# A change to a kernel

A Trainium2 kernel in raw Bass. Each change is traced through the code before it is run; then its result is given, and at the end why.

## The inputs

From the reference program:

~~~python
D_MODEL = 1024
BATCH = 1
SEQ = 512
DEPTH = 1
DEC_BATCH = 1
DEC_SEQ = 64
PAST_LEN = 512
CHUNK = 64
Q_BLOCK = 128
EPS = 1e-6
R_HEADS = 4
R_DK = 128
R_DV = 2 * R_DK
ROPE_BASE = 10000.0
D_HEADS = 4
D_DH = 128
D_DV = 2 * D_DH
R_QK_W = R_HEADS * R_DK
R_V_W = R_HEADS * R_DV
D_QK_W = D_HEADS * 2 * D_DH
D_V_W = D_HEADS * D_DV
SPLITS = (R_QK_W, R_QK_W, R_V_W, R_V_W, D_QK_W, D_QK_W, D_V_W, D_MODEL, D_MODEL)
SPLIT_POINTS = tuple(int(s) for s in np.cumsum(SPLITS)[:-1])
IN_W = int(sum(SPLITS))
N_GROUPS = 4
EXP_PER_GROUP = 4
N_EXPERTS = N_GROUPS * EXP_PER_GROUP
TOP_K = 2
D_FF = 512
kernel_name = "hybrid_retention_diffattn_hmoe_stream_step"
F32 = jnp.float32
_drawn_inputs = setup_inputs
def setup_inputs(seed: int = 0) -> dict:
    key = jax.random.key(seed)
    ks = jax.random.split(key, 32)
    nrm = lambda k, shape, scale: jax.random.normal(k, shape, F32) * scale
    gain = lambda k, shape: 1.0 + 0.02 * jax.random.normal(k, shape, F32)
    L = DEPTH
    return {
        "x_prompt": nrm(ks[0], (BATCH, SEQ, D_MODEL), 1.0),
        "x_sample": nrm(ks[1], (DEC_BATCH, DEC_SEQ, D_MODEL), 1.0),
        "cache_k": nrm(ks[2], (L, DEC_BATCH, PAST_LEN, D_HEADS, 2 * D_DH), 1.0),
        "cache_v": nrm(ks[3], (L, DEC_BATCH, PAST_LEN, D_HEADS, D_DV), 1.0),
        "state_ret": nrm(ks[4], (L, DEC_BATCH, R_HEADS, R_DK, R_DV), 1.0),
        "g_mix": gain(ks[5], (L, D_MODEL)),
        "w_in": nrm(ks[6], (L, D_MODEL, IN_W), D_MODEL ** -0.5),
        "g_q": gain(ks[7], (L, D_DH)),
        "g_k": gain(ks[8], (L, D_DH)),
        "lambda_q1": nrm(ks[9], (L, D_DH), 0.1),
        "lambda_k1": nrm(ks[10], (L, D_DH), 0.1),
        "lambda_q2": nrm(ks[11], (L, D_DH), 0.1),
        "lambda_k2": nrm(ks[12], (L, D_DH), 0.1),
        "g_ret": gain(ks[13], (L, R_DV)),
        "w_ret_o": nrm(ks[14], (L, R_V_W, D_MODEL), R_V_W ** -0.5),
        "g_sub": gain(ks[15], (L, D_DV)),
        "w_diff_o": nrm(ks[16], (L, D_V_W, D_MODEL), D_V_W ** -0.5),
        "w_out": nrm(ks[17], (L, D_MODEL, D_MODEL), D_MODEL ** -0.5),
        "g_ffn": gain(ks[18], (L, D_MODEL)),
        "w_group": nrm(ks[19], (L, D_MODEL, N_GROUPS), D_MODEL ** -0.5),
        "b_group": nrm(ks[20], (L, N_GROUPS), 0.01),
        "w_expert": nrm(ks[21], (L, D_MODEL, N_EXPERTS), D_MODEL ** -0.5),
        "b_expert": nrm(ks[22], (L, N_EXPERTS), 0.01),
        "w_gate": nrm(ks[23], (L, N_EXPERTS, D_MODEL, D_FF), D_MODEL ** -0.5),
        "w_up": nrm(ks[24], (L, N_EXPERTS, D_MODEL, D_FF), D_MODEL ** -0.5),
        "w_down": nrm(ks[25], (L, N_EXPERTS, D_FF, D_MODEL), D_FF ** -0.5),
    }
def setup_inputs(seed=0):
    import zlib
    import numpy as np
    out = dict(_drawn_inputs(seed))
    spreads = {}
    factors = {'g_k': 2.703,
     'g_ret': 2.899,
     'g_sub': 7.526,
     'b_group': 18.273,
     'b_expert': 16.227,
     'g_ffn': 3.097}
    for name, (base, spread) in spreads.items():
        noise = np.random.default_rng([zlib.crc32(name.encode()), seed]).standard_normal(out[name].shape)
        drawn = base * np.exp(spread * noise) if base else spread * noise
        out[name] = __import__('jax').numpy.asarray(drawn.astype(out[name].dtype))
    for name, factor in factors.items():
        out[name] = (out[name] * factor).astype(out[name].dtype)
    return out
~~~

## The kernel

This version passes the check below. Parts that the changes do not touch are left out, as marked.

~~~python
import math
import numpy as np
import concourse.bass as bass
from concourse import mybir
P = 128
D_MODEL = 1024
PROMPT = 512
SAMPLE = 64
PAST = 512
CHUNK = 64
TT = 5
PT = PROMPT // P
# ... lines 13 to 19 left out
KC = D_MODEL // P
COLS = 512
# ... lines 22 to 24 left out
XW = D_MODEL + 32
# ... lines 26 to 30 left out
BLK = 2048
WR = 4
RAW, SPL = 12, 8
IN_CHUNKS = IN_W // COLS
OUT_CHUNKS = 3 * D_MODEL // COLS
CHUNKS = IN_CHUNKS + OUT_CHUNKS
PURE = 8
BPC = D_MODEL * COLS // P // BLK
N0 = CHUNKS * BPC
# ... lines 40 to 45 left out
BLOCK = 32
STRIPS = P // BLOCK
TURNED = 16 * STRIPS * TT
# ... lines 49 to 53 left out
SECTION = [("k", 4096, 0), ("k", 4608, 512), ("q", 3072, 0), ("q", 3584, 512), ("rq", 0, 0), ("rk", 512, 0),
           ("v", 5120, 0), ("v", 5632, 512), ("rv", 1024, 0), ("rv", 1536, 512), ("gd", 7168, 0), ("gd", 7680, 512),
           ("rg", 2048, 0), ("rg", 2560, 512), ("gr", 6144, 0), ("gr", 6656, 512)]
DVE_CHUNKS = [c for c, (kind, _, _) in enumerate(SECTION) if kind in ("k", "q", "rq", "rk")]
GAMMA = [1.0 - 2.0 ** (-5.0 - h) for h in range(H)]
def shape_constants():
# ... lines 60 to 67 left out
    empty[:, :, D_MODEL] = SINK + np.arange(2 * P).reshape(2, P)
# ... lines 69 to 76 left out
    for h, g in enumerate(GAMMA):
# ... lines 78 to 88 left out
        self.eng, self.sem, self.n, self.base = eng, sem, 0, 0
# ... lines 90 to 93 left out
def build(nc, a, o):
# ... lines 95 to 112 left out
    fold = after("fold", [SAMPLE, COLS], f32)
# ... lines 114 to 135 left out
    X = end[0]
    stage_at = [X + 10240, X + 20480, X]
    stage = [at(f"stage{i}", [P, TT, COLS], f32, stage_at[i]) for i in range(3)]
    ring = stage[2]
    x_tok = at("x_tok", [P, TT, D_MODEL], f32, X + 30720)
    xT = at("xT", [P, KC, REAL], f32, X + 10240)
    warm = at("warm", [P, COLS], bf16, X + 51200)
    gmix_col = at("gmix_col", [P, KC], f32, X + 59392)
    sq_x = at("sq_x", [P, D_MODEL], f32, X + 98304)
    rot = at("rot", [P, 4, TT, DK // 2], f32, X + 77312)
    rot_tmp = after("rot_tmp", [P, 4, H, DK // 2], f32)
    sq_tmp = after("sq_tmp", [P, COLS], f32)
    od = at("od", [P, TT, D_MODEL], f32, X + 10240)
    turned = [at("turned0", [P, TT, COLS], f32, X + 30720), at("turned1", [P, TT, COLS], f32, X + 58880)]
# ... lines 150 to 179 left out
    ro = at("ro", [P, TT, D_MODEL], f32, X + 77312)
    gate_at = [X + 45056, X + 58880, X, X + 30720, X + 98304]
    gate = [at(f"gate{i}", [P, TT, COLS], f32, gate_at[i]) for i in range(5)]
    res0 = [at("res00", [P, COLS], f32, X + 53248), at("res01", [P, COLS], f32, X + 67072)]
    gffn = at("gffn", [P, D_MODEL], f32, X + 40960)
    md, x2 = od, ro
    od_turned = [at("od_turned0", [P, D_MODEL], f32, X + 98304), at("od_turned1", [P, D_MODEL], f32, X + 102400)]
    ro_turned = [at("ro_turned0", [P, D_MODEL], f32, X + 69120), at("ro_turned1", [P, D_MODEL], f32, X + 73216)]
# ... lines 188 to 211 left out
    raw_x = [at(f"raw_x{i}", [P, BLK], f32, at_) for i, at_ in enumerate(extra_at)]
    lo_x = [at(f"lo_x{i}", [P, BLK], f32r, at_) for i, at_ in enumerate(extra_at)]
# ... lines 214 to 226 left out
    y_exp0, y_exp1 = at("y_exp0", [P, D_MODEL], f32, X + 53248), at("y_exp1", [P, D_MODEL], f32, S_AT + 32768)
    y_exp = (y_exp0, y_exp1)
    rows_a = at("rows_a", [P, D_MODEL], f32, X + 93696)
# ... lines 230 to 237 left out
    ps = nc.alloc_psum_tensor("ps", [P, 8, COLS], f32)
# ... lines 239 to 241 left out
    zT = {"k": scratch("zT_k", D_MODEL, ROWS), "q": scratch("zT_q", D_MODEL, ROWS),
          "rq": scratch("zT_rq", COLS, ROWS), "rk": scratch("zT_rk", COLS, ROWS)}
    z = {"rk": scratch("z_rk", ROWS, COLS),
         "rv": scratch("z_rv", ROWS, D_MODEL), "rg": scratch("z_rg", ROWS, D_MODEL),
         "gr": scratch("z_gr", ROWS, D_MODEL), "gd": scratch("z_gd", ROWS, D_MODEL),
         "k": o["k_new"], "v": o["v_new"]}
    src_T = [None] + [scratch(f"src_T{s}", TT * D_MODEL, P) for s in (1, 2, 3)]
    x_slots = scratch("x_slots", PAD + 2 * P, XW)
    y_dram = o["y"]
    def tiles(ap, c0, c1, t0=0, t1=TT):
        return ap[t0 * P:t1 * P, c0:c1].rearrange("(t p) c -> p t c", p=P)
    def sem(name):
        return nc.alloc_semaphore(name)
    raw_full = [sem(f"raw_full{s}") for s in range(RAW)]
    hi_ready, lo_ready, blocks_used = sem("hi_ready"), sem("lo_ready"), sem("blocks_used")
    gmix_in, ident_in, gen_in, x_scaled = sem("gmix_in"), sem("ident_in"), sem("gen_in"), sem("x_scaled")
    raw_early, hi_early, lo_early = [sem(f"raw_early{i}") for i in range(3)], sem("hi_early"), sem("lo_early")
# ... lines 259 to 265 stand in the diff
    fold_ready, folded = sem("fold_ready"), sem("folded")
    z_ready, z_evacuated, z_staged = sem("z_ready"), sem("z_evacuated"), sem("z_staged")
    stage_stored = [sem(f"stage_stored{i}") for i in range(3)]
    ring_stored = [sem(f"ring_stored{t}") for t in range(TT)]
    z_turned, turned_stored = sem("z_turned"), [sem("turned_stored0"), sem("turned_stored1")]
    kq_in, lam_loaded = [sem("kq_in0"), sem("kq_in1")], sem("lam_loaded")
    v_in, vc_in = [sem("v_in0"), sem("v_in1")], sem("vc_in")
    vhi_ready, vlo_ready, mix_low = sem("vhi_ready"), sem("vlo_ready"), sem("mix_low")
    tr_ready, tr_evacuated = sem("tr_ready"), sem("tr_evacuated")
    lam_dots, lam_exps = sem("lam_dots"), sem("lam_exps")
    scores_ready, max_ready, exp_ready = sem("scores_ready"), sem("max_ready"), sem("exp_ready")
    mix_ready = sem("mix_ready")
    av_ready, o_squared, o_copied = sem("av_ready"), sem("o_squared"), sem("o_copied")
    rqk_in = [sem("rqk_in0"), sem("rqk_in1")]
    rv_in = [sem("rv_in0"), sem("rv_in1")]
    st_loaded = sem("st_loaded")
    s_ready, s_decayed, kw_ready, qint_ready = sem("s_ready"), sem("s_decayed"), sem("kw_ready"), sem("qint_ready")
# ... lines 283 to 289 stand in the diff
    wrs_ready, x2_squared, x2_rooted = sem("wrs_ready"), sem("x2_squared"), sem("x2_rooted")
    y_init, slots_empty = sem("y_init"), sem("slots_empty")
    logits_ready, top_ready, exps_ready = sem("logits_ready"), sem("top_ready"), sem("exps_ready")
    sel_ready, pos_ready, npass_ready = sem("sel_ready"), sem("pos_ready"), sem("npass_ready")
    row_ready, dispatched, meta_ready = sem("row_ready"), sem("dispatched"), sem("meta_ready")
    x_loaded = [sem("x_loaded0"), sem("x_loaded1")]
    slots_ready, onehot_ready = sem("slots_ready"), sem("onehot_ready")
    sample_kept, rows_a_in = sem("sample_kept"), sem("rows_a_in")
    x_tr, xhi_ready, xlo_ready = sem("x_tr"), sem("xhi_ready"), sem("xlo_ready")
    silu_ready, act_ready = sem("silu_ready"), sem("act_ready")
    a_tr, ahi_ready, alo_ready = sem("a_tr"), sem("ahi_ready"), sem("alo_ready")
    y_evac, y_scattered = sem("y_evac"), [sem("y_scattered0"), sem("y_scattered1")]
    y_half_ready, y_half_landed = sem("y_half_ready"), sem("y_half_landed")
    def chunk_block(n):
        c, half = divmod(n, BPC)
        if c < IN_CHUNKS:
            w, c0 = a["w_in"][0], SECTION[c][1]
        else:
            p, j = divmod(c - IN_CHUNKS, 2)
            w, c0 = a[("w_diff_o", "w_ret_o", "w_out")[p]][0], j * COLS
        return w[half * 512:(half + 1) * 512, c0:c0 + COLS].rearrange("(k p) c -> p k c", p=P)
# ... lines 311 to 334 left out
    def dense_hi(act, n):
        act.wait_ge(raw_full[dense_raw(n)], 16 * (n // WR + 1 if n < LAST else 1))
        if n >= LAST:
            act.wait_ge(p_evacuated, TT * (3 + n - LAST))
        elif n >= WR:
            act.wait_ge(blocks_used, n - WR + 1)
        nc.scalar.copy(hi_slots[dense_hi_at(n)], raw_slots[dense_raw(n)]).then_inc(hi_ready, 1)
    def dense_lo(dve, n):
        dve.wait_ge(hi_ready, n + 1)
        nc.vector.tensor_tensor(lo_slots[dense_raw(n)], raw_slots[dense_raw(n)], hi_slots[dense_hi_at(n)].bitcast(f32),
                                ALU.subtract).then_inc(lo_ready, 1)
# ... lines 346 to 371 left out
    def wait_product(eng, ready, chunks_before, c, t):
        if t < TT - 1:
            eng.wait_ge(ready, (TT - 1) * (c - chunks_before) + t + 1)
        else:
            eng.wait_ge(blocks_used, BPC * (c + 1))
    def out_unit(x, t):
        return TT * x + t if x < 4 else 4 * TT + 2 * ORDER.index(t) + x - 4
    def wait_out(eng, x, t):
# ... lines 380 to 383 left out
        else:
            eng.wait_ge(blocks_used, BPC * (IN_CHUNKS + x + 1))
# ... lines 386 to 392 left out
    small_n = {key: n for n, key in enumerate(mixes)}
# ... lines 394 to 396 left out
    def values_split(h, t):
        return (TT + PT) * h + sum(len(V_TILES[k]) for k in range(t + 1))
# ... lines 399 to 407 left out
    def scores_view(g):
# ... lines 409 to 411 left out
        return psf[:, 2 * COLS:2 * COLS + 2 * (PAST + SAMPLE)].rearrange("p (m c) -> p m c", m=2)
# ... lines 413 to 416 left out
    def first_landed(i):
        n, j = (0, i) if i < 3 else (1, i - 3)
        return raw_full[n] if i in (2, 4) else raw_early[i if i < 3 else i - 1]
    def first_count(i, early, whole):
        return (whole, 1 if i == 2 else 2) if i in (2, 4) else (early, (1, 2, None, 3)[i])
    def first_block(t, i):
        k0, k1 = FIRST_PARTS[i]
        return t[:, k0 // 4, k0 % 4 * COLS:((k1 - 1) % 4 + 1) * COLS]
    def source_column(s, t, half):
        return (ORDER[0] if s == 4 and t == ORDER[PT] and half == 0 else t) * P
    def source_bank(u):
        return 5 + u % 2
    BY_PE = source_unit(3, PT)
    def turned_source(s, t, c0, c1):
# ... lines 431 to 443 stand in the diff
    block = nc.Block()
    block.__enter__()
    @block.sync
    def _(sp):
# ... lines 448 to 453 stand in the diff
                sp.wait_ge(blocks_used, n - WR + 1)
# ... lines 455 to 461 stand in the diff
            if i == 0:
                sp.dma_start(gmix_col[:, :], a["g_mix_col"]).then_inc(gmix_in, 16)
            if i >= 2:
                sp.dma_start(first_block(raw, i).rearrange("p (k c) -> p k c", k=k1 - k0),
                             chunk_block(k0 // 4)[:, k0 % 4:(k1 - 1) % 4 + 1, :]).then_inc(first_landed(i), 16)
        dense_load(2)
# ... lines 468 to 474 stand in the diff
            i = DVE_CHUNKS.index(c)
            kind, _, c0 = SECTION[c]
            sp.wait_ge(z_turned, i + 1)
            for q in range(STRIPS):
                columns = zT[kind][c0:c0 + COLS, :].rearrange("(j a) (t q b) -> q a t j b", a=BLOCK, q=STRIPS, b=BLOCK)
# ... lines 480 to 512 stand in the diff
            g = n - FILL_AT
            if 0 <= g < NG:
                e = EPG * g
                sp.dma_start(x_slots[e * CAP:(e + EPG) * CAP, :].rearrange("(e c) x -> c e x", e=EPG)[0:P, :, :],
                             a["c_empty"][g % 2].unsqueeze(1).to_broadcast([P, EPG, XW])).then_inc(slots_empty, 16)
            elif g == NG:
                both = a["c_empty"].rearrange("s p x -> (s p) x")
                sp.dma_start(x_slots[PAD:PAD + 2 * P, :], both).then_inc(slots_empty, 16)
                sp.dma_start(y_dram[SINK:SINK + 2 * P, :], both[:, 0:D_MODEL]).then_inc(y_init, 16)
        def expert_load(j, i, q, e, kind, part):
            m = expert_block(i, q)
            if j is None and m < RAW:
# ... lines 525 to 533 stand in the diff
                elif m == SPL:
                    sp.wait_ge(y_init, 16 * TT)
                    sp.wait_ge(sample_kept, 16)
                    sp.wait_ge(row_ready, TT)
                    sp.wait_ge(x_loaded[1], 16)
                elif m == SPL + 2:
                    sp.wait_ge(x_loaded[0], 16)
            else:
                sp.wait_ge(blocks_used, number(0 if j is None else j, i, q) - RAW + 1)
            w, e = a[kind][0], EXPERT[e]
            if kind == "w_down":
                src = w[e, part * 256:(part + 1) * 256, :].rearrange("(p k) c -> p k c", p=P)
                dst = raw_of(i, q).rearrange("p (k c) -> p k c", k=2)
            else:
                src = w[e, part * 512:(part + 1) * 512, :].rearrange("(p k) c -> p k c", p=P)
                dst = raw_of(i, q).rearrange("p (k c) -> p k c", k=4)
            sp.dma_start(dst, src).then_inc(full_of(i, q), 16)
        def keep_x2(t):
            sp.wait_ge(p_evacuated, x2_done(t))
            sp.dma_start(y_dram[t * P:(t + 1) * P, :], x2[:, t, :]).then_inc(sample_kept if t == PT else y_init, 16)
        def expert_pass(j):
            for i in range(NE):
                for q, (kind, part) in enumerate((("w_up", 0), ("w_up", 1), ("w_gate", 0), ("w_gate", 1))):
                    expert_load(j, i, q if i else 2 + q, i, kind, part)
                if j is None and i == 0:
# ... lines 559 to 565 left out
        sp.wait_ge(npass_ready, 1)
        passes = sp.value_load(npass[0:1, 0:1], min_val=1, max_val=TT)
        with sp.If(passes > 1):
            with sp.Fori(1, passes) as j:
                expert_pass(j)
        sp.wait_ge(y_half_landed, 16)
        for k in range(2):
            sp.wait_ge(y_scattered[k], 16 * (NE // 2))
    @block.gpsimd
    def _(pool):
        own = Steps(pool, pool_step)
        dma = pool.dma_start
# ... lines 578 to 592 left out
        def load_values(h):
            lo, up = h * DV, (h + 1) * DV
            dma(v_tok[:, h % 2, 0:PT, :], tiles(z["v"], lo, up, 0, PT)).then_inc(v_in[h % 2], 16)
            dma(v_tok[0:SAMPLE, h % 2, PT, :], z["v"][PROMPT:REAL, lo:up]).then_inc(v_in[h % 2], 16)
        def load_cached_values(h):
            dma(vc_tok[:, :, :], a["cache_v"][0, 0, :, h, :].rearrange("(t p) c -> p t c", p=P)).then_inc(vc_in, 16)
        def load_ret_keys(h):
            dma(rqT[h % 2][:, :], zT["rq"][h * DK:(h + 1) * DK, :]).then_inc(rqk_in[h % 2], 16)
            dma(rkT[h % 2][:, :], zT["rk"][h * DK:(h + 1) * DK, :]).then_inc(rqk_in[h % 2], 16)
            dma(rk_tok[:, h % 2, :, :], tiles(z["rk"], h * DK, (h + 1) * DK)).then_inc(rqk_in[h % 2], 16)
        def load_ret_values(h):
            dma(rv_tok[:, h % 2, :, :], tiles(z["rv"], h * DV, (h + 1) * DV)).then_inc(rv_in[h % 2], 16)
        def load_state(h):
            dma(st_in[:, :], a["state_ret"][0, 0, h]).then_inc(st_loaded, 16)
        def store_states(h):
# ... lines 608 to 613 stand in the diff
        def load_residual(t):
            if t == 0:
                for k in range(2):
                    dma(res0[k][:, :], a["x_prompt"][0, 0:P, k * COLS:(k + 1) * COLS]).then_inc(res_in[0], 16)
            elif t < PT:
                dma(rows_out[:, t, 0:D_MODEL], a["x_prompt"][0, t * P:(t + 1) * P, :]).then_inc(res_in[t], 16)
            else:
                dma(rows_out[0:SAMPLE, t, 0:D_MODEL], a["x_sample"][0]).then_inc(res_in[t], 16)
        for c, (kind, _, c0) in enumerate(SECTION[0:PURE]):
            if c == PURE - 1:
                load_keys(1)
                pool.wait_ge(turned_stored[1], 3 * TURNED)
                pool.wait_ge(stage_stored[0], stored(PURE - 2, 0))
                load_values(0)
                load_cached_values(0)
# ... lines 629 to 634 left out
            elif kind in "kv":
                dma(tiles(z[kind], c0, c0 + COLS, 0, PT), stage[c % 3][:, 0:PT, :]).then_inc(stage_stored[c % 3], 16)
                dma(z[kind][PROMPT:REAL, c0:c0 + COLS], stage[c % 3][0:SAMPLE, PT, :])\
                    .then_inc(stage_stored[c % 3], 16)
            else:
                dma(tiles(z[kind], c0, c0 + COLS), stage[c % 3][:, :, :]).then_inc(stage_stored[c % 3], 16)
            if c == 4:
                for n, name in enumerate(("lambda_q1", "lambda_k1", "lambda_q2", "lambda_k2")):
# ... lines 643 to 647 left out
        for u in range(TT * PURE, TT * IN_CHUNKS):
# ... lines 649 to 682 left out
            else:
                r = g - UNITS
                h = r // TT
                if r == 1:
                    pool.wait_ge(av_ready, UNITS)
                    load_state(0)
                    load_ret_values(1)
                if t == PT and h + 2 < H:
                    pool.wait_ge(kw_ready, h + 1)
                    pool.wait_ge(qint_ready, h + 1)
                    pool.wait_ge(s_ready, TT * (h + 1))
                    load_ret_keys(h + 2)
                if t == 0 and h >= 1:
                    pool.wait_ge(state_evacuated, TT * h)
                    load_state(h)
# ... lines 698 to 703 stand in the diff
                    for k in range(TT):
                        pool.wait_ge(ring_stored[k], 16 * (14 - PURE))
                    load_gate("gd", 0, 0)
            kind, _, c0 = SECTION[c]
            pool.wait_ge(z_evacuated, u + 1)
            dma(z[kind][t * P:(t + 1) * P, c0:c0 + COLS], ring[:, t, :]).then_inc(ring_stored[t], 16)
        pool.wait_ge(state_evacuated, UNITS)
        for k in range(TT):
            pool.wait_ge(ring_stored[k], 16 * (14 - PURE))
        load_gate("rg", 1, 3)
        for k in range(TT):
            pool.wait_ge(ring_stored[k], 16 * (IN_CHUNKS - PURE))
        load_gate("rg", 0, 2)
# ... lines 717 to 723 stand in the diff
        pool.wait_ge(src_ready, TT)
        dma(count_up[:, :], a["c_count"]).then_inc(router_in, 16)
# ... lines 726 to 734 stand in the diff
                pool.wait_ge(slo_ready, source_unit(3, t) + 2)
            else:
                pool.wait_ge(src_transposed, 2)
            load_residual(t)
        pool.wait_ge(slots_empty, 16 * (NG + 1))
        for n, t in enumerate(ORDER):
            rows = P if t < PT else SAMPLE
            if n == TT - BY_PRODUCT:
                pool.wait_ge(dispatched, 16 * 2 * n)
                pool.wait_ge(sample_kept, 16)
                dma(rows_a[:, :], x_slots[CAP * EXPERT[0]:CAP * EXPERT[0] + P, 0:D_MODEL]).then_inc(rows_a_in, 16)
            pool.wait_ge(row_ready, n + 1)
            if n == TT - BY_PRODUCT:
                pool.wait_ge(rows_a_in, 16)
            for k in range(2):
                pool.indirect_dma_start(out=x_slots,
# ... lines 751 to 767 left out
        def scatter_half(c, e, landed):
            pool.wait_ge(y_evac, 2 * e + c + 1)
            pool.wait_ge(y_scattered[(NE - 1) % 2], 16 * (e // 2))
            pool.indirect_dma_start(out=y_dram.rearrange("r (c x) -> (r c) x", c=2),
                                    out_offset=bass.IndirectOffsetOnAxis(ap=s_half[:, c:c + 1], axis=0),
                                    in_=y_exp[(NE - 1) % 2][:, c * COLS:(c + 1) * COLS], in_offset=None,
# ... lines 774 to 794 left out
        def last_scatters(j):
            for c, landed in enumerate((y_half_landed, y_scattered[(NE - 1) % 2])):
# ... lines 797 to 815 left out
    def _(act):
# ... lines 817 to 832 left out
            if i == 0:
                act.wait_ge(gmix_in, 16)
            act.wait_ge(xT_in[i], 16)
            for k in range(*FIRST_PARTS[i]):
                nc.scalar.activation(s_hi[:, k, 0:REAL], xT[:, k, :], ACT.Copy, scale=gmix_col[:, k:k + 1])\
                    .then_inc(xThi_ready, 1)
        def source_hi(s, t, halves=(0, 1)):
            rows = P if t < PT else SAMPLE
            for half in halves:
                u = source_unit(s, t) + half
                act.wait_ge(src_transposed, u - BY_PE + 1)
                if len(halves) == 1 and half == 0:
                    act.wait_ge(logits_ready, 1)
                c0 = source_column(s, t, half)
# ... lines 847 to 860 stand in the diff
                                 accum_out=stat[:, 0, t, 0:1]).then_inc(x_squared, 1)
        first_load(0)
        first_load(1)
        act.wait_ge(warm_ready, 1)
        own(nc.scalar.activation(sq_x[:, 0:1], eps[:, 0:1], ACT.Copy))
        tokens_hi(0)
        first_hi(0)
        for i in range(1, len(FIRST_PARTS)):
            first_hi(i)
            tokens_hi(i)
        dense_hi(act, 2)
        dense_hi(act, 3)
        act.wait_ge(x_padded, 1)
        for t in range(TT):
# ... lines 875 to 905 left out
        def evacuate(key, pairs):
            act.wait_ge(tr_ready, small_n[key] + 1)
            for n, (dst, src) in enumerate(pairs):
# ... lines 909 to 935 left out
        def square_x2(t):
            rows = slice(0, P if t < PT else SAMPLE)
            act.wait_ge(p_evacuated, x2_done(t))
            nc.scalar.activation(psf[rows, 3 * COLS:5 * COLS], x2[rows, t, :], ACT.Square,
                                 accum_out=stat[rows, 0, t, 0:1]).then_inc(x2_squared, 1)
        def root_x2(t):
            rows = slice(0, P if t < PT else SAMPLE)
            act.wait_ge(x2_squared, ORDER.index(t) + 1)
            nc.scalar.activation(x2_rms[rows, 0, t:t + 1], stat[rows, 0, t, 0:1], ACT.Sqrt, scale=1.0 / D_MODEL,
# ... lines 945 to 955 left out
        for c in range(PURE):
            kind = SECTION[c][0]
            for t in range(TT):
# ... lines 959 to 962 left out
                if c and t in (1, 2):
                    dense_hi(act, 2 * c + 1 + t)
# ... lines 965 to 977 left out
        for g in range(UNITS):
# ... lines 979 to 989 left out
            if t in (1, 2):
                dense_hi(act, 2 * c + 1 + t)
            evacuate_z(c, t)
            if g >= 2:
                square_o(g - 2)
        for r in range(UNITS):
            h, t = divmod(r, TT)
            c = PURE + H + h
            if r == 0:
                mixed_part(UNITS - 1)
            if t in (1, 2):
                dense_hi(act, 2 * c + 1 + t)
            if r == 2:
                root()
            if r == UNITS - 1:
                open_gate(0)
# ... lines 1006 to 1011 stand in the diff
                square_ro(r - 1)
        square_ro(UNITS - 1)
        loaded_hi(1, PT)
        root()
        def lower_half_of(x):
            wait_out(act, x, PT)
            if x == 0:
                act.wait_ge(z_evacuated, TT * IN_CHUNKS)
            else:
                act.wait_ge(p_evacuated, TT * x if x < 5 else out_unit(4, PT) + 1)
            lower_half(out_unit(x, PT) % 2)
# ... lines 1023 to 1030 stand in the diff
                    dense_hi(act, LAST)
                if x % 2 == 1 and t >= 2:
# ... lines 1033 to 1038 stand in the diff
        source_hi(3, PT)
        for n, t in enumerate(ORDER):
            if n:
                square_x2(ORDER[n - 1])
                source_hi(4, ORDER[n - 1])
                root_x2(ORDER[n - 1])
            if t == PT:
                lower_half_of(4)
                lower_half_of(5)
            if n in (2, 3):
                split_hi(act, 0, 0, n)
            if n == PT:
                source_hi(4, t, (0,))
            if n:
                exps(ORDER[n - 1])
# ... lines 1054 to 1072 left out
        def weigh(j, i, step, q_end):
# ... lines 1074 to 1081 left out
            for c in range(2):
                if i == NE - 1 and c == 1:
                    act.wait_ge(blocks_used, number(j, step, q_end))
                nc.scalar.activation(y_exp[i % 2][:, c * COLS:(c + 1) * COLS], ps[:, (0 if i == NE - 1 else 2) + c, :], ACT.Copy,
# ... lines 1086 to 1130 left out
    def _(dve):
# ... lines 1132 to 1139 left out
            own(v.reciprocal(stat[:, 3, :, :], stat[:, 2, :, :]))
        def source_lo(s, t, halves=(0, 1)):
            for half in halves:
                u = source_unit(s, t) + half
                dve.wait_ge(shi_ready, u + 1)
                ks, rows = slice(4 * half, 4 * half + 4), P if t < PT else SAMPLE
                c0 = source_column(s, t, half)
                hi = s_hi[:, ks, c0:c0 + rows]
                lo = s_lo[:, ks, c0:c0 + rows] if t < PT else s_hi[:, ks, c0 + rows:c0 + 2 * rows]
                v.tensor_tensor(lo, ps[:, source_bank(u), :].rearrange("p (k c) -> p k c", k=4)[:, :, 0:rows],
                                hi.bitcast(f32), ALU.subtract).then_inc(slo_ready, 1)
        def loaded_lo(s, t):
            rows, c0 = P if t < PT else SAMPLE, t * P
            dve.wait_ge(shi_ready, source_unit(s, t) + 2)
            hi = s_hi[:, :, c0:c0 + rows]
# ... lines 1155 to 1164 stand in the diff
            dve.wait_ge(fold_ready, n + 1)
            return v.tensor_tensor(fold[:, :], ps[0:SAMPLE, bank, :], fold[:, :], ALU.add)
        def sum_dense(c):
            sum_halves(z_bank(TT * c + PT), c).then_inc(folded, 1)
        own(v.memset(stat[:, :, :, :], 1.0))
        own(v.memset(eps[:, :], EPS))
        v.memset(warm[:, :], 0.0).then_inc(warm_ready, 1)
        v.memset(x_tok[SAMPLE:P, PT, :], 0.0).then_inc(x_padded, 1)
        def tokens_lo(i):
            for k in range(*FIRST_PARTS[i]):
                dve.wait_ge(xThi_ready, k + 1)
                v.scalar_tensor_tensor(s_lo[:, k, :], xT[:, k, 0:PROMPT], gmix_col[:, k:k + 1],
                                       s_hi[:, k, 0:PROMPT].bitcast(f32), ALU.mult, ALU.subtract)
                v.scalar_tensor_tensor(s_hi[:, k, REAL:ROWS], xT[:, k, PROMPT:REAL], gmix_col[:, k:k + 1],
                                       s_hi[:, k, PROMPT:REAL].bitcast(f32), ALU.mult, ALU.subtract)\
# ... lines 1180 to 1189 left out
        dense_lo(dve, 2)
        dense_lo(dve, 3)
        dve.wait_ge(x_squared, TT)
        ask_root(stat[:, 0, :, :], D_MODEL)
# ... lines 1194 to 1222 left out
        for c, (kind, _, _) in enumerate(SECTION[0:PURE]):
# ... lines 1224 to 1228 left out
            for t in range(TT):
# ... lines 1230 to 1254 left out
                if c and t in (1, 2):
                    dense_lo(dve, 2 * c + 1 + t)
# ... lines 1257 to 1280 left out
        def values_lo(h, t):
            for n, (k, cached) in enumerate(V_TILES[t]):
# ... lines 1283 to 1291 left out
        for g in range(UNITS):
# ... lines 1293 to 1303 left out
            if t in (1, 2):
                dense_lo(dve, 2 * c + 1 + t)
# ... lines 1306 to 1314 left out
        def norm_attention(t):
            for h, ins in enumerate(head_norm(od, t, gsub)):
# ... lines 1317 to 1319 left out
                else:
                    ins.then_inc(src_ready, 1)
# ... lines 1322 to 1339 left out
        for r in range(UNITS):
# ... lines 1341 to 1355 left out
            if t in (1, 2):
                dense_lo(dve, 2 * c + 1 + t)
# ... lines 1358 to 1364 left out
            if r in (4, 6, 8, 10, 12):
                norm_attention((r - 4) // 2)
                dve.wait_ge(src_ready, (r - 4) // 2 + 1)
                turn_source(1, (r - 4) // 2)
# ... lines 1369 to 1381 left out
        def gated_ro(t):
            for ins in head_norm(ro, t, gret):
                own(ins)
            for k in range(2):
                dve.wait_ge(gate_in[2 + k], 16)
                part = ro[:, t, k * COLS:(k + 1) * COLS]
                ins = v.tensor_tensor(part, part, gate[2 + k][:, t, :], ALU.mult)
                ins.then_inc(*((dve_step, 1) if k == 0 else (src_ready, 1)))
            own.n += 1
# ... lines 1391 to 1396 left out
        def router_weights():
            dve.wait_ge(router_in, 80)
            dve.wait_ge(src_ready, TT)
            own(v.tensor_tensor(w_r[:, :, :], w_r[:, :, :], gffn_col[:, :].unsqueeze(2).to_broadcast([P, KC, NR]),
                                ALU.mult))
            own(v.tensor_copy(w_rs[:, :, 0:NR], w_r[:, :, :]))
            v.tensor_tensor(w_rs[:, :, NR:2 * NR], w_r[:, :, :], w_rs[:, :, 0:NR].bitcast(f32), ALU.subtract)\
                .then_inc(wrs_ready, 1)
        def evacuate_out(x, t):
            p, k = divmod(x, 2)
            if t == PT:
                wait_out(dve, x, t)
                own(sum_halves(out_unit(x, t) % 2, IN_CHUNKS + x))
            else:
                wait_out(dve, x, t)
            rows, cols = slice(0, P if t < PT else SAMPLE), slice(k * COLS, (k + 1) * COLS)
            out = md[rows, t, cols]
# ... lines 1414 to 1420 stand in the diff
                v.tensor_tensor(out, product_t, g_t, ALU.mult).then_inc(p_evacuated, 1)
            elif p == 1:
                own(v.tensor_tensor(g_t, product_t, g_t, ALU.mult))
                v.tensor_tensor(out, out, g_t, ALU.add).then_inc(p_evacuated, 1)
            else:
                v.tensor_tensor(x2[rows, t, cols], product_t, g_t, ALU.add).then_inc(p_evacuated, 1)
        for x in range(4):
            c = IN_CHUNKS + x
            for t in range(TT):
# ... lines 1430 to 1443 stand in the diff
                if x == 2 and t == 3:
                    router_weights()
                if x == 3 and t == 3:
                    dense_lo(dve, LAST)
                if x % 2 == 1 and t >= 2:
                    loaded_lo(2 + x // 2, t - 2)
                if x == 2 and t < 2:
                    loaded_lo(2, 3 + t)
        def rows_of_tile(t):
            rows = slice(0, P if t < PT else SAMPLE)
            v.scalar_tensor_tensor(rows_out[rows, t, 0:D_MODEL], x2[rows, t, :], x2_rms[rows, 1, t:t + 1],
                                   gffn[rows, :], ALU.mult, ALU.mult)
        def root_of_tile(t):
            rows = slice(0, P if t < PT else SAMPLE)
# ... lines 1458 to 1499 left out
        def place_rows(t):
            rows = slice(0, P if t < PT else SAMPLE)
            w_out = rows_out[rows, t, D_MODEL + 1:D_MODEL + 1 + NE]
# ... lines 1503 to 1513 left out
        dense_lo(dve, LAST + 1)
# ... lines 1515 to 1517 left out
        v.memset(rows_out[:, :, D_MODEL + 1 + NE:XW], 0.0)
        v.tensor_copy(rows_out[:, :, D_MODEL:D_MODEL + 1], tok_id.unsqueeze(2))
        for n, t in enumerate(ORDER):
# ... lines 1521 to 1559 left out
        def row_notes(i):
            row = x_exp[i % 2][:, D_MODEL:D_MODEL + 1]
# ... lines 1562 to 1566 left out
            v.tensor_copy(slot_w[:, i:i + 1], x_exp[i % 2][:, D_MODEL + 1 + EXPERT[i]:D_MODEL + 2 + EXPERT[i]]).then_inc(meta_ready, 1)
# ... lines 1568 to 1594 left out
        before = [own.n]
# ... lines 1596 to 1623 left out
        before[0] = own.n
# ... lines 1625 to 1629 left out
    def _(pe):
# ... lines 1631 to 1642 left out
        def dense(s, c, t, ready, within=None):
# ... lines 1644 to 1656 left out
            for k in range(KC):
                half, kk = divmod(k, 4)
                n, cols = BPC * c + half, slice(kk * COLS, (kk + 1) * COLS)
# ... lines 1660 to 1669 left out
                if k == 3 and within is not None:
# ... lines 1671 to 1684 left out
        def scores(g):
# ... lines 1686 to 1691 left out
            base = 2 * COLS
            for m in range(2):
# ... lines 1694 to 1697 left out
                else:
                    first, width = base + m * (PAST + SAMPLE), PAST + SAMPLE
                    cut = COLS - first % COLS
# ... lines 1701 to 1731 left out
        def first_chunk():
            def rows(t):
                return slice(t * P, (t + 1) * P)
            for i, (k0, k1) in enumerate(FIRST_PARTS):
                pe.wait_ge(*first_count(i, hi_early, hi_ready))
                for k in range(k0, k1):
                    half, cols = k // 4, slice(k % 4 * COLS, (k % 4 + 1) * COLS)
# ... lines 1739 to 1853 left out
        for n, t in enumerate(ORDER):
# ... lines 1855 to 1883 left out
        for half in range(2):
            placed_rows(1, half)
        positions(PT)
        for half in range(2):
# ... lines 1888 to 1893 left out
        def rows_in(j, i):
# ... lines 1895 to 1902 left out
        def up_gate(j, i, e, q0, first=False):
# ... lines 1904 to 1908 left out
            for b in range(4):
# ... lines 1910 to 1912 left out
                if first and e == 0 and b == 3:
                    rows_in(j, 1)
# ... lines 1915 to 1917 left out
                for kk in range(4):
                    k, cols = 4 * (b % 2) + kk, slice(kk * COLS, (kk + 1) * COLS)
# ... lines 1920 to 1928 left out
        def down(j, i, e, q0, first=False, between=False):
# ... lines 1930 to 1932 left out
            for b in range(2):
                q = q0 + b
                pe.wait_ge(lo_ready, number(j, i, q) + 1)
                for kk in range(2):
                    for c in range(2):
                        k, cols = 2 * b + kk, slice((2 * kk + c) * COLS, (2 * kk + c + 1) * COLS)
# ... lines 1939 to 1943 left out
        def down_by_halves(j, e):
# ... lines 1945 to 1947 left out
            for c in range(2):
                for k in range(FK):
                    q, cols = k // 2, slice((2 * (k % 2) + c) * COLS, (2 * (k % 2) + c + 1) * COLS)
# ... lines 1951 to 1953 left out
        def expert_pass(j):
# ... lines 1955 to 1958 left out
            else:
                rows_in(j, 0)
                up_gate(j, 0, e0, 2)
                rows_in(j, 1)
                acts_in(e0)
            up_gate(j, 1, e0 + 1, 0, first)
            rows_in(j, 2)
            down(j, 1, e0, 4, first)
            for i in range(2, NE - 1):
                acts_in(e0 + i - 1)
                up_gate(j, i, e0 + i, 0)
                rows_in(j, i + 1)
# ... lines 1971 to 1982 left out
def stored(c, s):
    return sum({"k": 32, "v": 32, "rk": 16}.get(SECTION[k][0], 0) for k in range(min(c + 1, PURE)) if k % 3 == s)
_INS = ["x_prompt", "x_sample", "cache_v", "state_ret", "w_in", "g_q", "g_k", "lambda_q1",
        "lambda_k1", "lambda_q2", "lambda_k2", "g_ret", "w_ret_o", "g_sub", "w_diff_o", "w_out", "g_ffn", "w_group",
        "b_group", "w_expert", "b_expert", "w_gate", "w_up", "w_down"]
_OUTS = {"y": (SINK + 2 * P, D_MODEL), "k_new": (REAL, D_MODEL), "v_new": (REAL, D_MODEL),
         "s_prompt": (H, DK, DV), "s_sample": (H, DK, DV)}
def kernel(**inputs):
# ... lines 1991 to 1994 left out
    x_T = np.concatenate([inputs["x_prompt"][0], inputs["x_sample"][0]], axis=0).T
# ... lines 1996 to 2008 left out
~~~

## The check

Each version is built for the chip and then run in the instruction-level simulator with its race detector on. The run must end, and the outputs must be finite and agree with the reference within bounds. A version can fail by a data race, a semaphore race, a deadlock, NaN or inf, wrong values, a read of memory that it has not written, or a refusal by the build. The simulator fills memory that was never written with NaN and refuses most reads of bytes that still belong to an earlier tile.

## Change 1, to the kernel above

~~~diff
--- before.py
+++ after.py
@@ -259,7 +259,7 @@
     xT_in = [sem(f"xT_in{i}") for i in range(len(FIRST_PARTS))]
     warm_ready, xThi_ready, xTlo_ready = sem("warm_ready"), sem("xThi_ready"), sem("xTlo_ready")
     rot_in, ret_in, router_in = sem("rot_in"), sem("ret_in"), sem("router_in")
-    rows_in = [sem(f"rows_in{t}") for t in range(TT)]
+    x_in = [sem(f"x_in{t}") for t in range(TT)]
     x_padded, x_squared, ms_ready, rms_ready = sem("x_padded"), sem("x_squared"), sem("ms_ready"), sem("rms_ready")
     shi_ready, slo_ready = sem("shi_ready"), sem("slo_ready")
     act_step, dve_step, pool_step = sem("act_step"), sem("dve_step"), sem("pool_step")
@@ -283,7 +283,7 @@
     ro_ready, ro_squared, ro_copied = sem("ro_ready"), sem("ro_squared"), sem("ro_copied")
     state_ready, state_evacuated, state_stored = sem("state_ready"), sem("state_evacuated"), sem("state_stored")
     src_ready, src_transposed, src_turned = sem("src_ready"), sem("src_transposed"), sem("src_turned")
-    src_stored = [sem("src_stored0"), sem("src_stored1")]
+    src_stored = [sem(f"src_stored{t}") for t in range(TT)]
     gate_in = [sem(f"gate_in{i}") for i in range(5)]
     gate_opened, res_in = sem("gate_opened"), [sem(f"res_in{t}") for t in range(TT)]
     p_ready, p_evacuated = sem("p_ready"), sem("p_evacuated")
@@ -431,13 +431,14 @@
         if s == 3:
             return ro[:, t, c0:c1]
         return (od_turned if s == 1 else ro_turned)[t % 2][:, c0:c1]
+    def turned_count(s, t, half=0):
+        return TT * (s - 1) + PT * half + t + 1
     def stored_source(s, t, half=0):
-        tiles_of = [k for k in range(PT if s == 3 else TT) if k % 2 == t % 2 and k <= t]
-        strips = sum(STRIPS if k < PT else SAMPLE // BLOCK for k in tiles_of)
-        whole = 2 * STRIPS + (SAMPLE // BLOCK if t % 2 == PT % 2 else 0)
-        return 16 * (whole * min(s - 1, 2) + 2 * STRIPS * half + strips)
+        return 16 * (STRIPS if t < PT else SAMPLE // BLOCK) * (s + half)
+    def source_columns(half):
+        return (0, D_MODEL) if half is None else (half * COLS, (half + 1) * COLS)
     def landed_source(s, t, half=0):
-        return 16 * (s + 1 + half)
+        return 16 * (s + half)
     def source_rows(s, t):
         rows = P if t < PT else SAMPLE
         return (od if s != 2 else ro)[:, t, :].rearrange("p (k c) -> p k c", k=KC)[:, :, 0:rows]
@@ -448,6 +449,8 @@
         def dense_load(n):
             if n == LAST:
                 sp.wait_ge(state_stored, 32 * H)
+                for t in (3, PT):
+                    sp.wait_ge(src_stored[t], stored_source(2, t))
             elif n > LAST:
                 sp.wait_ge(src_ready, 2 * TT)
             elif n >= WR:
@@ -455,7 +458,7 @@
             sp.dma_start(raw_slots[dense_raw(n)].rearrange("p (k c) -> p k c", k=4), chunk_block(n))\
                 .then_inc(raw_full[dense_raw(n)], 16)
         def load_x(t):
-            sp.dma_start(x_tok[:, t, :], a["x_prompt"][0, t * P:(t + 1) * P, :]).then_inc(rows_in[t], 16)
+            sp.dma_start(x_tok[:, t, :], a["x_prompt"][0, t * P:(t + 1) * P, :]).then_inc(x_in[t], 16)
         for i, (k0, k1) in enumerate(FIRST_PARTS):
             sp.dma_start(xT[:, k0:k1, :], a["x_T"][k0 * P:k1 * P, :].rearrange("(k p) c -> p k c", p=P))\
                 .then_inc(xT_in[i], 16)
@@ -468,7 +471,7 @@
         dense_load(3)
         for t in range(PT):
             load_x(t)
-        sp.dma_start(x_tok[0:SAMPLE, PT, :], a["x_sample"][0]).then_inc(rows_in[PT], 16)
+        sp.dma_start(x_tok[0:SAMPLE, PT, :], a["x_sample"][0]).then_inc(x_in[PT], 16)
         sp.dma_start(ident, a["c_gen"][:, 0:P]).then_inc(ident_in, 16)
         sp.dma_start(gen[:, P:], a["c_gen"][:, P:]).then_inc(gen_in, 16)
         def store_turned(c):
@@ -480,33 +483,7 @@
                 blocks = turned[i % 2][q * BLOCK:(q + 1) * BLOCK, :, :].rearrange("a t (j b) -> a t j b", b=BLOCK)
                 for t in range(TT):
                     sp.dma_start(columns[q][:, t], blocks[:, t]).then_inc(turned_stored[i % 2], 16)
-        def reload_sources(s, ts, n_turned, half=None):
-            c0, c1 = (0, D_MODEL) if half is None else (half * COLS, (half + 1) * COLS)
-            for i, t in enumerate(ts):
-                sp.wait_ge(src_turned, n_turned + i + 1)
-                blocks = turned_source(s, t, c0, c1)
-                columns = src_T[s][t * D_MODEL + c0:t * D_MODEL + c1, :]\
-                    .rearrange("(j a) (q b) -> q a j b", a=BLOCK, q=STRIPS, b=BLOCK)
-                for q in range(STRIPS if t < PT else SAMPLE // BLOCK):
-                    sp.dma_start(columns[q], blocks[q * BLOCK:(q + 1) * BLOCK, :].rearrange("a (j b) -> a j b", b=BLOCK))\
-                        .then_inc(src_stored[t % 2], 16)
-            for t in ts[-2:]:
-                sp.wait_ge(src_stored[t % 2], stored_source(s, t, half or 0))
-            for t in ts:
-                sp.dma_start(source_rows(s, t)[:, c0 // P:c1 // P, :],
-                             src_T[s][t * D_MODEL + c0:t * D_MODEL + c1, 0:P if t < PT else SAMPLE]
-                             .rearrange("(k p) c -> p k c", p=P)).then_inc(rows_in[t], 16)
         for n in range(4, N0):
-            if n == BPC * 15:
-                reload_sources(1, (0, 1), 0)
-            if n == BPC * 16:
-                reload_sources(1, (2, 3, 4), 2)
-            if n == BPC * 18:
-                reload_sources(2, (0, 1, 2), TT)
-            if n == BPC * 19:
-                reload_sources(2, (3, 4), TT + 3)
-            if n == BPC * 20:
-                reload_sources(3, (0, 1, 2, 3), 2 * TT, 0)
             dense_load(n)
             if n % BPC == 1 and n // BPC - 3 in DVE_CHUNKS:
                 store_turned(n // BPC - 3)
@@ -525,9 +502,6 @@
                 if m < 2:
                     sp.wait_ge(p_evacuated, TT * (m + 1))
                 elif m < WR:
-                    if m == 2:
-                        reload_sources(3, (0, 1), 2 * TT + PT, 1)
-                        reload_sources(3, (2, 3), 2 * TT + PT + 2, 1)
                     sp.wait_ge(blocks_used, LAST - 2)
                 elif m < SPL:
                     sp.wait_ge(blocks_used, LAST - 1 + m - WR)
@@ -608,6 +582,12 @@
             pool.wait_ge(state_evacuated, TT * (h + 1))
             dma(o["s_prompt"][h], st_out[:, 0, :]).then_inc(state_stored, 16)
             dma(o["s_sample"][h], st_out[:, 1, :]).then_inc(state_stored, 16)
+        def reload_source(s, t, half=None):
+            c0, c1 = source_columns(half)
+            pool.wait_ge(src_stored[t], stored_source(s, t, half or 0))
+            dma(source_rows(s, t)[:, c0 // P:c1 // P, :],
+                src_T[s][t * D_MODEL + c0:t * D_MODEL + c1, 0:P if t < PT else SAMPLE]
+                .rearrange("(k p) c -> p k c", p=P)).then_inc(res_in[t], 16)
         def load_gate(kind, half, i):
             c0 = half * COLS
             dma(gate[i][:, :, :], tiles(z[kind], c0, c0 + COLS)).then_inc(gate_in[i], 16)
@@ -698,6 +678,8 @@
                     if h + 1 < H:
                         load_ret_values(h + 1)
                     store_states(h - 1)
+                if r in range(6, 6 + 2 * TT, 2):
+                    reload_source(1, (r - 6) // 2)
                 if r == 17:
                     pool.wait_ge(kw_ready, H)
                     pool.wait_ge(s_ready, TT * (H - 1))
@@ -717,7 +699,7 @@
         load_gate("gd", 1, 1)
         pool.wait_ge(ro_squared, UNITS)
         for t in (3, PT):
-            pool.wait_ge(src_stored[t % 2], stored_source(1, t))
+            pool.wait_ge(src_stored[t], stored_source(1, t))
         load_gate("gr", 0, 4)
         store_states(H - 1)
         dma(gffn[:, :], a["g_ffn"][0].partition_broadcast(P)).then_inc(router_in, 16)
@@ -726,9 +708,14 @@
         dma(w_r[:, :, 0:NG], a["w_group"][0].rearrange("(k p) c -> p k c", p=P)).then_inc(router_in, 16)
         dma(gffn_col[:, :], a["g_ffn_col"]).then_inc(router_in, 16)
         dma(w_r[:, :, NG:NG + NE], a["w_expert"][0].rearrange("(k p) c -> p k c", p=P)).then_inc(router_in, 16)
+        for t in range(TT):
+            reload_source(2, t)
         pool.wait_ge(src_ready, 2 * TT)
         load_gate("gr", 1, 2)
         pool.wait_ge(p_evacuated, 2 * TT)
+        for half in range(2):
+            for t in range(PT):
+                reload_source(3, t, half)
         load_residual(0)
         for t in range(1, TT):
             if t < PT:
@@ -847,14 +834,25 @@
                 nc.scalar.copy(s_hi[:, 4 * half:4 * half + 4, c0:c0 + rows],
                                ps[:, source_bank(u), :].rearrange("p (k c) -> p k c", k=4)[:, :, 0:rows])\
                     .then_inc(shi_ready, 1)
+        def store_source(s, t, half=None):
+            c0, c1 = source_columns(half)
+            act.wait_ge(src_turned, turned_count(s, t, half or 0))
+            if half:
+                act.wait_ge(res_in[t], landed_source(s, t))
+            columns = src_T[s][t * D_MODEL + c0:t * D_MODEL + c1, :]\
+                .rearrange("(j a) (q b) -> q a j b", a=BLOCK, q=STRIPS, b=BLOCK)
+            blocks = turned_source(s, t, c0, c1)
+            for q in range(STRIPS if t < PT else SAMPLE // BLOCK):
+                act.dma_start(columns[q], blocks[q * BLOCK:(q + 1) * BLOCK, :].rearrange("a (j b) -> a j b", b=BLOCK))\
+                    .then_inc(src_stored[t], 16)
         def loaded_hi(s, t):
             rows = P if t < PT else SAMPLE
             if s > 1:
                 wait_out(act, 2 * s - 3, t)
-            act.wait_ge(rows_in[t], landed_source(s, t, 1 if s == 3 else 0))
+            act.wait_ge(res_in[t], landed_source(s, t, 1 if s == 3 else 0))
             nc.scalar.copy(s_hi[:, :, t * P:t * P + rows], source_rows(s, t)).then_inc(shi_ready, 2)
         def square_x(t):
-            act.wait_ge(rows_in[t], 16)
+            act.wait_ge(x_in[t], 16)
             if t:
                 act.wait_ge(x_squared, t)
             nc.scalar.activation(sq_x[:, :], x_tok[:, t, :], ACT.Square,
@@ -1006,6 +1004,8 @@
             evacuate_z(c, t)
             if r < 2:
                 square_o(UNITS - 2 + r)
+            if r in range(5, 5 + 2 * TT, 2):
+                store_source(1, (r - 5) // 2)
             if r >= 16:
                 loaded_hi(1, r - 16)
             if r >= 1:
@@ -1023,8 +1023,8 @@
         for x in range(4):
             c = IN_CHUNKS + x
             for t in range(TT):
-                if t in (1, 2):
-                    dense_hi(act, 2 * c + 1 + t)
+                if t in ((0, 1) if x == 0 else (1, 2)):
+                    dense_hi(act, 2 * c + 1 + t + (x == 0))
                 if x == 0 and t == 3:
                     open_gate(1)
                 if x == 3 and t == 3:
@@ -1033,6 +1033,13 @@
                     loaded_hi(2 + x // 2, t - 2)
                 if x == 2 and t < 2:
                     loaded_hi(2, 3 + t)
+                if x == 0 and 1 <= t < PT:
+                    store_source(2, t - 1)
+                if x == 1 and t == 0:
+                    store_source(2, 3)
+                    store_source(2, PT)
+                if x >= 2 and t < PT:
+                    store_source(3, t, x - 2)
             lower_half_of(x)
         dense_hi(act, LAST + 1)
         loaded_hi(3, 3)
@@ -1155,10 +1162,10 @@
             lo = s_lo[:, :, c0:c0 + rows] if t < PT else s_hi[:, :, c0 + rows:c0 + 2 * rows]
             v.tensor_tensor(lo, source_rows(s, t), hi.bitcast(f32), ALU.subtract).then_inc(slo_ready, 2)
         def turn_source(s, t, half=None):
-            c0, c1 = (0, D_MODEL) if half is None else (half * COLS, (half + 1) * COLS)
+            c0, c1 = source_columns(half)
             rows = slice(0, P if t < PT else SAMPLE)
             if s < 3 and t >= 2:
-                dve.wait_ge(src_stored[t % 2], stored_source(s, t - 2))
+                dve.wait_ge(src_stored[t - 2], stored_source(s, t - 2))
             v.transpose(turned_source(s, t, c0, c1)[rows], (od if s != 2 else ro)[rows, t, c0:c1])\
                 .then_inc(src_turned, 1)
         def sum_halves(bank, n):
@@ -1414,7 +1421,7 @@
             if p < 2:
                 g_t = open_gates(p, k)[rows, t, :]
             else:
-                dve.wait_ge(res_in[t], 32 if t == 0 else 16)
+                dve.wait_ge(res_in[t], (landed_source(3, t, 1) if t < PT else landed_source(2, t)) + (32 if t == 0 else 16))
                 g_t = rows_out[rows, t, cols] if t else res0[k][:, :]
             product_t = ps[rows, out_unit(x, t) % 2, :] if t < PT else fold[:, :]
             if p == 0:
@@ -1430,14 +1437,15 @@
                 if x == 0 and t == 0:
                     take_root()
                 evacuate_out(x, t)
-                if t in (1, 2):
-                    dense_lo(dve, 2 * c + 1 + t)
-                if x == 0:
-                    gated_ro(t)
-                    if t == 1:
+                if t in ((0, 1) if x == 0 else (1, 2)):
+                    dense_lo(dve, 2 * c + 1 + t + (x == 0))
+                if x == 0 and t >= 1 or x == 1 and t == 0:
+                    k = t - 1 if x == 0 else PT
+                    gated_ro(k)
+                    if k == 1:
                         dve.wait_ge(state_stored, 32 * H)
-                    dve.wait_ge(src_ready, TT + t + 1)
-                    turn_source(2, t)
+                    dve.wait_ge(src_ready, TT + k + 1)
+                    turn_source(2, k)
                 if x >= 2 and t < PT:
                     dve.wait_ge(p_evacuated, TT * x + t + 1)
                     turn_source(3, t, x - 2)
~~~

### Trace

1. Diff by hunk:
   - `rows_in` splits: token loads use `x_in[t]`, source reloads use `res_in[t]`.
   - `src_stored` grows from two semaphores (by parity) to five (by tile).
   - `turned_count`, `stored_source`, `source_columns` and `landed_source` are new or changed.
   - SP loses `reload_sources` and gains two waits at `LAST`.
   - Pool gains `reload_source`; ACT gains `store_source`.
   - Block splits 34 and 35 move a tile earlier, and `gated_ro` and turn 2 move a tile later.
   - The residual wait count rises.

2. Token loads. `load_x` and the sample load increment `x_in[t]` by 16, and `square_x` waits for 16 on it. The PE-side `rows_in(j, i)` is a local function, unrelated to the old list. No other printed line uses the old list.

3. Turn counts. DVE turns s=1 tiles 0..4 (1..5), s=2 tiles 0..4 (6..10), s=3 half 0 tiles 0..3 (11..14), then half 1 (15..18). `turned_count` gives (1,0)=1, (2,4)=10, (3,0)=11, (3,2,1)=17 and (3,3,1)=18. These agree.

4. Store counts. Four strips add 64 per whole tile; PT has two strips and adds 32. `stored_source` gives 64, 128, 192 and 256 for t<PT, and 32 and 64 for PT. Can two stores of one tile be in flight together, so that a wait is met by the wrong one?
   - store(2,t) follows `loaded_hi(1,t)` on ACT. That waits for `res_in[t]` at 16, whose reload waited for 64 (32 for PT).
   - store(3,t,0) at x=2 follows `loaded_hi(2,t)`: tiles 0..2 at x=1, tile 3 at x=2, t=0.
   - store(3,t,1) waits for `res_in[t]` at 48.
   
   Each batch is complete before the next begins, as the Trainium skill's DMA page demands of a shared semaphore.

5. Landing counts on `res_in[t]` are 16, 32, 48 and 64, then the residual: 96 for tile 0, 80 for tiles 1..3, and 48 for PT. Can the residual of tile 0 meet `loaded_hi(3,0)`, which waits for 64? `load_residual(0)` follows `reload_source(3,3,1)` on Pool with no wait printed between. That reload needs `src_stored[3]` at 256, hence ACT's store(3,3,1) at x=3, t=3. ACT runs `loaded_hi(3,0)` at t=2, before it. So 64 had been reached before the residual's DMAs start.

6. Residuals 1..3 wait for `slo_ready` at `source_unit(3, t) + 2`, which follows the copy that waited for 64. PT's residual comes after Pool has seen ACT pass x=3, and `loaded_hi(2,PT)` waited for 32 at x=2, t=1. No count mixes.

7. Source 1 schedule. DVE turns tile 0 at r=4, ACT stores at r=5, Pool reloads at r=6; the last triple is r=12, 13, 14. Turn(1,2) at r=8 waits for `src_stored[0]` at 64, issued at ACT r=5. ACT reads tile 0 at r=16. Pool's pause at r=6 holds back the ring store of that unit; ACT at r=5 needs only the store from unit r=0. No cycle.

8. Source 2 schedule. DVE at x=0, t=1..4 handles k=0..3, and at x=1, t=0 handles k=4. ACT stores k=0..2 at x=0, t=1..3, then 3 and 4 at x=1, t=0. Turn(2,2) at x=0, t=3 needs store(2,0) from ACT t=1. Turn(2,4) needs `src_stored[2]` at 128, issued at ACT x=0, t=3. DVE evacuates (0,PT) before turn(2,3); ACT finishes `lower_half_of(0)` before store(2,3). Both queues agree. For k=1 the wait on `state_stored` is kept, and Pool issues `store_states(H - 1)` before its source-2 reloads.

9. Blocks 34 and 35. At x=0, c=16: t=0 gives 34 and t=1 gives 35. At x=1, c=17: t=1 gives 36 and t=2 gives 37. `dense_hi(34)` needs 31 blocks used and 35 needs 32, both of chunk 15, whose evacuations precede on ACT. No gap or repeat appears.

10. Source 3 schedule. `loaded_hi(3,0)` at x=3, t=2 precedes store(3,2,1). It needs reload(3,0,1), which needs store(3,0,1) at t=0 and not the stores behind it. Pool issues all of half 0 first, and those stores are at x=2. Store(3,0,1) needs reload(3,0,0), which Pool reaches after 10 evacuations. No circular wait.

11. Removed SP blocks: which loads relied on them? `LAST` is 42. The two `ro_turned` tiles span X+69120..77312, 8192 bytes, one raw block. New waits on tiles 3 and PT cover both parities at `LAST`; earlier tiles are covered because turns 3 and 4 waited for 1 and 2, and turn 2 for 0. The addresses of the raw slots are left out. For m=2 and 3 the wait for 40 used blocks matches the ring slots of blocks 38 and 39, and s=3 turns live in `ro`, not in those slots.

12. Data overwrites.
   - reload(2,t) writes `ro[:, t]` after turn and store.
   - turn(3,t) rewrites it after `loaded_lo(2,t)`, which waited for ACT's copy; tile 3's low split is at x=2, t=0.
   - reload(3,t,0) writes columns 0..511 of `od` while x=3 uses 512..1023.
   - reload(3,t,1) follows turn(3,t,1).
   - For tiles 0..3, x2 overwrites `ro` only after the count of 80 or 96, which includes that reload and its stores.
   
   Disjoint or ordered in each case.

13. Gates. `load_gate("gr", 0, 4)` covers X+98304 and the two `od_turned` tiles; waits for stored(1,3) and stored(1,PT) are kept. `load_gate("gr", 1, 2)` waits for `src_ready` at 10, after the delayed `gated_ro(PT)` has read gate 2. Gate 4 is first needed at x=2, and the load behind that wait, of gate 2, only at x=3, so the delay of one tile makes no cycle.

14. Legality. ACT already issues `first_load`; plain copies from ACT are HWDGE, and Pool's are SWDGE, neither casting. The DRAM views match the removed ones.

15. The riskiest new access is the residual of tile 0, sharing `res_in[0]` with reload(3,0,1); it is closed by ACT running `loaded_hi(3,0)` before store(3,3,1), which Pool waits for. Next is the `LAST` load over `ro_turned`, closed by its two new waits. Remaining doubt lies in omitted lines. The forecast is a pass.

Verdict before the run: it passes the check (chance of passing: 80 in 100).

### Result

The version passed the check. It also gave the right result on a Trainium2 chip.

## Why change 1 passed

A near version failed with a semaphore race:

~~~text
SemaphoreRace: Activation (I-3058) increments semaphore 203:src_stored0 from 192 to 208 and is not ordered after Pool (I-1305)'s wait for it >= 192, which can be met by Activation (I-3026) (incremented it to 144), Activation (I-3027) (incremented it to 160), Activation (I-3028) (incremented it to 176), Activation (I-3029) (incremented it to 192) and also by Activation (I-3027) (incremented it to 160), Activation (I-3028) (incremented it to 176), Activation (I-3029) (incremented it to 192) and this update: on hardware the wait may pass after either.
~~~

From that version to this one:

~~~diff
--- before.py
+++ after.py
@@ -714,8 +714,8 @@
         load_gate("gr", 1, 2)
         pool.wait_ge(p_evacuated, 2 * TT)
-        load_residual(0)
         for half in range(2):
             for t in range(PT):
                 reload_source(3, t, half)
+        load_residual(0)
         for t in range(1, TT):
             if t < PT:
@@ -838,4 +838,6 @@
             c0, c1 = source_columns(half)
             act.wait_ge(src_turned, turned_count(s, t, half or 0))
+            if half:
+                act.wait_ge(res_in[t], landed_source(s, t))
             columns = src_T[s][t * D_MODEL + c0:t * D_MODEL + c1, :]\
                 .rearrange("(j a) (q b) -> q a j b", a=BLOCK, q=STRIPS, b=BLOCK)
~~~

The weakest place is the shared count on `src_stored[t]`: the four strip stores of source 3, half 1, increment the semaphore on which Pool still waits for half 0. For tile 0, `stored_source(3, 0)` is 16 * 4 * 3 = 192, and half 1 begins with 192 to 208.

The near version's message names exactly this: Pool's wait for at least 192 could be met by increments that include the 192 to 208 update. That version lacked `if half:` with `act.wait_ge(res_in[t], landed_source(s, t))`. Here ACT waits for 48 on `res_in[0]`. The third increment of 16 comes only from `reload_source(3, 0, 0)`, which Pool issues after its wait for 192, so half 1 is ordered behind that wait.

The count of 48 works because `load_residual(0)` now follows all source-3 reloads. Issued earlier, its 32 would likely lift `res_in[0]` from 32 to 64 without that reload (not run apart). The new place is safe because Pool first needs `src_stored[3]` at 256, and ACT issues those stores after `loaded_hi(3, 0)` has waited for 64.

The rule comes from the message; the Trainium skill's "DMA: Bandwidth & Descriptors" gives its ground on hardware: DMAs in flight that share a semaphore can meet a wait early.

The trace in hindsight. Step 4 decided it: it named `res_in[t]` at 48 as the wait that keeps the half-1 stores behind Pool's wait, which is the line the near version lacked. Step 5 closed the companion risk, the residual's 32 on `res_in[0]`. Step 11 left the raw slot addresses open, and step 13's first use of gate 4 rests on the left-out `open_gates`; the clean run shows no race there in the simulator, and the chip run gave the right result.

To carry over. When two batches of DMA stores share one semaphore, check that the second batch is issued only after a signal that follows the consumer's wait for the first or all the increments which that wait counts, and that no other DMA can raise that signal's count early.
